# A change to a kernel

A Trainium2 kernel in raw Bass. Each change is traced through the code before it is run; then its result is given, and at the end why.

## The inputs

From the reference program:

~~~python
D_MODEL = 1024
BATCH = 1
SEQ = 256
DEPTH = 2
GRID_W = 64
CTX_LEN = 256
EPS = 1e-6
NEG_INF = -1e30
HEAD_DIM = 64
A_Q_HEADS = 8
A_KV_HEADS = 2
A_GROUP = A_Q_HEADS // A_KV_HEADS
B_Q_HEADS = 8
B_KV_HEADS = 2
B_GROUP = B_Q_HEADS // B_KV_HEADS
WINDOW = 128
Q_BLOCK = 128
BAND_SPAN = Q_BLOCK + 2 * WINDOW
ROPE_THETA = 10000.0
ROPE_PAIRS = HEAD_DIM // 4
A_QD = A_Q_HEADS * HEAD_DIM
A_KVD = A_KV_HEADS * HEAD_DIM
B_QD = B_Q_HEADS * HEAD_DIM
B_KVD = B_KV_HEADS * HEAD_DIM
ATTN_SPLITS = (A_QD, A_QD + A_KVD, A_QD + 2 * A_KVD, A_QD + 2 * A_KVD + B_QD, A_QD + 2 * A_KVD + B_QD + B_KVD)
ATTN_IN_DIM = A_QD + 2 * A_KVD + B_QD + 2 * B_KVD
ATTN_OUT_DIM = A_QD + B_QD
GLA_HEADS = 4
GLA_DK = D_MODEL // (2 * GLA_HEADS)
GLA_DV = D_MODEL // GLA_HEADS
GLA_KD = GLA_HEADS * GLA_DK
GLA_VD = GLA_HEADS * GLA_DV
GLA_RANK = 16
GLA_GATE_NORM = 16.0
GLA_CHUNK = 64
GLA_IN_DIM = 2 * GLA_KD + 2 * GLA_VD + 2 * GLA_RANK
PEER_HEADS = 8
PEER_N_KEYS = 128
PEER_TOPK = 16
def setup_inputs(seed: int = 0) -> dict:
    key = jax.random.key(seed)
    ks = jax.random.split(key, 23)
    def nrm(k, shape, scale):
        return scale * jax.random.normal(k, shape, jnp.float32)
    def gain(k, shape):
        return 1.0 + 0.02 * jax.random.normal(k, shape, jnp.float32)
    return {
        'x': nrm(ks[0], (BATCH, SEQ, D_MODEL), 1.0),
        'c': nrm(ks[1], (BATCH, D_MODEL), 1.0),
        'ctx': nrm(ks[2], (BATCH, CTX_LEN, D_MODEL), 1.0),
        'c_ctx': nrm(ks[3], (D_MODEL,), 1.0),
        'ada_w': nrm(ks[4], (DEPTH, D_MODEL, 6 * D_MODEL), 0.5 * D_MODEL ** -0.5),
        'ada_b': nrm(ks[5], (DEPTH, 6 * D_MODEL), 0.02),
        'norm_mix': gain(ks[6], (DEPTH, D_MODEL)),
        'norm_ffn': gain(ks[7], (DEPTH, D_MODEL)),
        'attn_w_in': nrm(ks[8], (N_EVEN, D_MODEL, ATTN_IN_DIM), D_MODEL ** -0.5),
        'attn_sink': nrm(ks[9], (N_EVEN, A_Q_HEADS), 1.0),
        'attn_q_gain': gain(ks[10], (N_EVEN, HEAD_DIM)),
        'attn_k_gain': gain(ks[11], (N_EVEN, HEAD_DIM)),
        'attn_w_out': nrm(ks[12], (N_EVEN, ATTN_OUT_DIM, D_MODEL), ATTN_OUT_DIM ** -0.5),
        'gla_w_in': nrm(ks[13], (N_ODD, D_MODEL, GLA_IN_DIM), D_MODEL ** -0.5),
        'gla_gate_w': nrm(ks[14], (N_ODD, 2, GLA_RANK, GLA_KD), GLA_RANK ** -0.5),
        'gla_gate_b': nrm(ks[15], (N_ODD, 2, GLA_KD), 0.1),
        'gla_head_gain': gain(ks[16], (N_ODD, GLA_DV)),
        'gla_w_out': nrm(ks[17], (N_ODD, GLA_VD, D_MODEL), GLA_VD ** -0.5),
        'peer_wq': nrm(ks[18], (DEPTH, D_MODEL, PEER_HEADS * PEER_QUERY_DIM), D_MODEL ** -0.5),
        'peer_keys': nrm(ks[19], (DEPTH, PEER_HEADS, 2, PEER_N_KEYS, PEER_HALF), PEER_HALF ** -0.5),
        'peer_u': nrm(ks[20], (DEPTH, PEER_N_EXPERTS, D_MODEL), D_MODEL ** -0.5),
        'peer_v': nrm(ks[21], (DEPTH, PEER_N_EXPERTS, D_MODEL), 1.0),
        'final_norm': gain(ks[22], (D_MODEL,)),
    }
def setup_inputs(seed=0):
    import zlib
    import numpy as np
    out = dict(_drawn_inputs(seed))
    spreads = {}
    factors = {'norm_mix': 3.013,
     'attn_sink': 44.948,
     'attn_q_gain': 6.828,
     'attn_k_gain': 5.751,
     'gla_gate_b': 3.124,
     'gla_head_gain': 13.755,
     'final_norm': 7.668}
    for name, (base, spread) in spreads.items():
        noise = np.random.default_rng([zlib.crc32(name.encode()), seed]).standard_normal(out[name].shape)
        drawn = base * np.exp(spread * noise) if base else spread * noise
        out[name] = jnp.asarray(drawn.astype(out[name].dtype))
    for name, factor in factors.items():
        out[name] = (out[name] * factor).astype(out[name].dtype)
    return out
~~~

## The kernel

This version passes the check below. Parts that the changes do not touch are left out, as marked.

~~~python
from contextlib import ExitStack
import concourse.bass as bass
import numpy as np
from concourse import mybir
F32 = mybir.dt.float32
U32 = mybir.dt.uint32
ALU = mybir.AluOpType
ACT = mybir.ActivationFunctionType
AX_X = mybir.AxisListType.X
P = 128
D = 1024
KC = D // P
SEQ = 256
LAT_TILES = SEQ // P
TILES = 2 * LAT_TILES
WBLK = 512
EPS = 1e-6
LAYERS = 2
SECTIONS = 6
MOD_DIM = SECTIONS * D
HEAD_DIM = 64
GRID_W = 64
ROPE_PAIRS = HEAD_DIM // 4
HEADS_A = 8
ATTN_HEADS = 16
KV_GROUP = 4
ATTN_IN = 1536
ATTN_SCALE = HEAD_DIM**-0.5
B_OFF = 768
WINDOW = 128
GLA_HEADS = 4
DK = 128
DV = 256
KD = GLA_HEADS * DK
VD = GLA_HEADS * DV
RANK = 16
GATE_NORM = 16.0
CHUNK = 64
# ... lines 39 to 45 left out
DIAGS = 4
PROB_BUFS = 4
# ... lines 48 to 60 left out
def shape_constants():
    c = np.zeros((P, C_COLS), np.float32)
    i = np.arange(P)
    same = (i[:, None] // CHUNK) == (i[None, :] // CHUNK)
# ... lines 65 to 69 left out
    for t in range(LAT_TILES):
        query, key = t * P + i[:, None], (1 - t) * P + i[None, :]
# ... lines 72 to 84 left out
def build(nc, x, c, ctx, c_ctx, ada_w, ada_b, norm_mix, norm_ffn, attn_w_in, attn_sink, attn_q_gain,
          attn_k_gain, attn_w_out, gla_w_in, gla_gate_w, gla_gate_b, gla_head_gain, gla_w_out,
          peer_wq, peer_keys, peer_u, peer_v, final_norm, consts, out, stop=99):
    mod_dram = nc.dram_tensor("mod_dram", (2, LAYERS, SECTIONS, D), F32, kind="Internal").ap()
    expert_u = peer_u.rearrange("l e d -> (l e) d")
    expert_v = peer_v.rearrange("l e d -> (l e) d")
    blocks = []
    def stream(name, w, n):
# ... lines 93 to 114 stand in the diff
        def sem(name):
            return es.enter_context(nc.semaphore(name))
        xs = sb("xs", [P, TILES, D])
        wring = sb("wring", [P, WSLOTS, KC, WBLK])
        mod_rows = sb("mod_rows", [P, 2, 2, D])
        gate_rows = sb("gate_rows", [P, 2, D])
# ... lines 121 to 127 left out
        query_w = wring[:, WSLOTS - 1, :, :].rearrange("p k (s n) -> p s k n", s=2)
        bank = [es.enter_context(nc.psum_tensor(f"bank{i}", [P, WBLK], F32)) for i in range(8)]
        def at(start, *dims):
            n = int(np.prod(dims))
            v = work[:, start:start + n]
            if len(dims) == 2:
                return v.rearrange("p (a b) -> p a b", a=dims[0])
            if len(dims) == 3:
# ... lines 136 to 143 stand in the diff
        h = at(16384, TILES, D)
        kdup = at(12288, 2, 4, P)
        swapped = at(13312, 640)
        squares = at(13952, 640)
        qk_gain = at(14592, 2, HEAD_DIM)
        sinks = at(14720, HEADS_A)
# ... lines 150 to 210 left out
        silu_r = mod_rows[:, :, 0, :]
# ... lines 212 to 214 left out
        w_loaded = [sem(f"w_loaded{i}") for i in range(WSLOTS)]
        bank_filled = [sem(f"bank_filled{i}") for i in range(8)]
        bank_drained = [sem(f"bank_drained{i}") for i in range(8)]
# ... lines 218 to 221 left out
        pool_loads = sem("pool_loads")
        stored = sem("stored")
# ... lines 224 to 242 left out
        silu_exp = sem("silu_exp")
        normed_ready = sem("normed_ready")
        sigmoid_ready = sem("sigmoid_ready")
        silu_ready = sem("silu_ready")
        pool_step = sem("pool_step")
        residual_ready = sem("residual_ready")
        gate_loads = sem("gate_loads")
        u_in = [sem(f"u_in{i}") for i in range(RING)]
        v_in = [sem(f"v_in{i}") for i in range(RING)]
        u_free = sem("u_free")
        v_free = sem("v_free")
        y_free = sem("y_free")
        idx_u_ready = sem("idx_u_ready")
# ... lines 256 to 275 left out
        class Steps:
            def __init__(self, eng, done):
                self.eng, self.done, self.base, self.n = eng, done, 0, 0
            def link(self, ins):
                self.n += 1
                ins.then_inc(self.done, 1)
                self.eng.wait_ge(self.done, self.base + self.n)
# ... lines 283 to 291 left out
        turn = {}
        weights_done = {}
        def open_bank(pe, key, b):
            n = uses[b]
            uses[b] += 1
            turn[key] = (b, n)
            if n:
                pe.wait_ge(bank_drained[b], n)
            return bank[b]
        def wait_bank(eng, key):
            b, n = turn[key]
            eng.wait_ge(bank_filled[b], n + 1)
            return b
        def wait_drained(eng, key):
            b, n = turn[key]
            eng.wait_ge(bank_drained[b], n + 1)
        def wait_weights(pe, name, b):
            n = block_at[name, b]
            pe.wait_ge(w_loaded[slot_of[n]], 16 * (load_no[n] + 1))
# ... lines 311 to 317 stand in the diff
        mod_loads = [key_loads[0] + 16, key_loads[0] + 16 * 2]
        gla_loads = mod_loads[1] + 16 * 3
        key_loads[1] = gla_loads + 16 * 2
        final_loads = key_loads[1] + 16
        final_rows = 3 * TILES + LAT_TILES + LAT_TILES
        attn_steps = [(t, hd) for t in range(TILES) for hd in range(ATTN_HEADS)]
# ... lines 324 to 338 left out
        def _(pe):
            count = Count()
            def conditions():
                pe.wait_ge(cond_in_ready, 48)
# ... lines 343 to 358 stand in the diff
                elif name == "oT1":
                    pe.wait_ge(normed_ready, t + 1)
                else:
                    pe.wait_ge(h_ready, count.next("h"))
                for half in range(2):
                    j = (2 * t + half) % 4
                    b = open_bank(pe, (name, t, half), j)
                    for k in range(4):
                        c0 = (4 * half + k) * P
                        mm = pe.transpose(b[:, k * P:(k + 1) * P], src[:, t, c0:c0 + P], ident)
                    mm.then_inc(bank_filled[j], 1)
            def turn_rows(name, src, tiles):
                for t in range(tiles):
                    turn_tile(name, src, t)
                for key in last_four(name, tiles):
                    wait_drained(pe, key)
            def project(name, src, n_cols, tiles_of):
                step = 0
                for n in range(-(-n_cols // WBLK)):
                    cols = min(WBLK, n_cols - n * WBLK)
                    w = wait_weights(pe, name, n)
                    for t in tiles_of(n):
                        j = 4 + step % 2
                        step += 1
                        b = open_bank(pe, (name, n, t), j)
                        for k in range(KC):
# ... lines 385 to 391 stand in the diff
                for t in range(tiles):
                    for n in range(2):
                        b = open_bank(pe, (name, n, t), 4 + n)
                        for k in range(KC):
                            mm = pe.matmul(b[:, :], srcT[:, k, t * P:(t + 1) * P], w[n][:, k, :],
                                           start=(k == 0), stop=(k == KC - 1))
                        mm.then_inc(bank_filled[4 + n], 1)
                        weights_done[name, n] = turn[name, n, t]
# ... lines 400 to 403 left out
            def attention():
                for t in range(TILES):
                    pe.wait_ge(qk_ready, t + 1)
                    for g in range(3):
                        j = (3 * t + g) % 4
                        b = open_bank(pe, ("qkT", t, g), j)
                        for k in range(4):
                            if g < 2:
                                c0 = g * B_OFF + k * P
                                src = proj[:, t, c0:c0 + P]
                            else:
                                src = kdup[:, t % 2, k, :]
                            mm = pe.transpose(b[:, k * P:(k + 1) * P], src, ident)
                        mm.then_inc(bank_filled[j], 1)
                for g in range(8, 3 * TILES):
                    wait_drained(pe, ("qkT", g // 3, g % 3))
                for i in range(len(attn_steps) + 3):
                    if i < len(attn_steps) and i % 2 == 0:
                        for n in range(i, i + 2):
                            t, hd = attn_steps[n]
                            kind, hh = divmod(hd, HEADS_A)
                            rows = slice(HEAD_DIM * (hh % 2), HEAD_DIM * (hh % 2) + HEAD_DIM)
# ... lines 426 to 428 left out
                            pe.matmul(b[:, 0:TILES * P - k0], qkT[rows, kind * 4 + hh // 2, t * P:(t + 1) * P],
                                      qkT[rows, 8 + kind * 2 + hh // KV_GROUP, k0:TILES * P],
                                      start=True, stop=True).then_inc(bank_filled[j], 1)
                    if 2 <= i < len(attn_steps) + 2:
# ... lines 433 to 437 left out
                        for k in range(nk):
                            mm = pe.transpose(b[:, k * P:(k + 1) * P], probs[:, m % PROB_BUFS, k * P:(k + 1) * P], ident)
                        mm.then_inc(bank_filled[j], 1)
                    if i >= 3:
# ... lines 442 to 449 left out
                        for k in range(nk):
                            mm = pe.matmul(b[:, 0:HEAD_DIM], probsT[:, m % PROB_BUFS, k * P:(k + 1) * P],
# ... lines 452 to 454 left out
            def gla():
                pe.wait_ge(pool_loads, gla_loads)
                for d in range(2):
                    b = open_bank(pe, ("gateT", d), d)
                    for t in range(TILES):
                        mm = pe.transpose(b[0:RANK, t * P:(t + 1) * P], gate_low[:, t, d * RANK:(d + 1) * RANK], ident)
# ... lines 461 to 576 left out
            def experts(layer, tiles):
# ... lines 578 to 620 left out
                for key in last_four(f"fT{layer}", tiles):
                    wait_drained(pe, key)
# ... lines 623 to 654 left out
        def _(sp):
            sp.dma_start(cst[:, :], consts).then_inc(cond_in_ready, 16)
            sp.dma_start(cond_in[0:KC, :], c.rearrange("b (k p) -> (b k) p", p=P)).then_inc(cond_in_ready, 16)
            sp.dma_start(cond_in[KC:2 * KC, :], c_ctx.rearrange("(k p) -> k p", p=P)).then_inc(cond_in_ready, 16)
            def load_query(layer, tiles, head, slot):
                src = peer_wq[layer].rearrange("(k p) n -> p k n", p=P)[:, :, bass.ds(head * 2 * P, 2 * P)]
                sp.wait_ge(query_loaded, head * 16 + layer * PEER_HEADS * 16)
                sp.dma_start(query_w[:, slot, :, :], src).then_inc(query_loaded, 16)
# ... lines 663 to 669 stand in the diff
                    if layer + head:
                        sp.wait_ge(query_loaded, 16 * (layer * PEER_HEADS + head))
                    if layer:
                        sp.wait_ge(query_done, base)
                    sp.dma_start(query_w[:, head, :, :], src).then_inc(query_loaded, 16)
                with sp.Fori(1, PEER_HEADS // 2) as pair:
                    for slot in range(2):
                        sp.wait_ge(query_done, pair * (2 * tiles) + (base + (slot - 1) * tiles))
                        load_query(layer, tiles, pair * 2 + slot, slot)
            for n, (name, b, src, cols) in enumerate(blocks):
# ... lines 680 to 682 left out
                if before is not None:
                    j, m = weights_done[blocks[before][0], blocks[before][1]]
                    sp.wait_ge(bank_filled[j], m + 1)
                sp.dma_start(wring[:, slot_of[n], :, 0:cols], src).then_inc(w_loaded[slot_of[n]], 16)
# ... lines 687 to 691 left out
        def _(act):
            steps = Steps(act, act_step)
            count = Count()
            def conditions():
                wait_bank(act, "cond")
                act.activation(cond_tmp, bank[7][:, 0:2 * KC], ACT.Exp, scale=-1.0).then_inc(cond_exp_ready, 1)
            def sum_squares(srcs, junk, n, first=0):
                for i in range(first, first + n):
                    ins = act.activation(junk(i), srcs(i), ACT.Square, accum_out=stat[:, i:i + 1])
                ins.then_inc(sumsq_ready, 1)
# ... lines 702 to 706 left out
            def turn_tile(name, dst, t):
                for half in range(2):
                    b = wait_bank(act, (name, t, half))
                    act.activation(dst[:, 4 * half:4 * half + 4, t * P:(t + 1) * P],
                                   bank[b][:, :].rearrange("p (k n) -> p k n", k=4),
                                   ACT.Copy).then_inc(bank_drained[b], 1)
# ... lines 713 to 722 left out
            def attn_in():
                for n in range(ATTN_IN // WBLK):
                    for t in range(TILES):
                        b = wait_bank(act, ("attn_in", n, t))
# ... lines 727 to 912 left out
        def _(pool):
            steps = Steps(pool, pool_step)
            link = steps.link
            def load(dst, src):
                pool.dma_start(dst, src).then_inc(pool_loads, 16)
            def row(src, n, parts=P):
                return src.rearrange("(a n) -> a n", a=1).to_broadcast((parts, n))
            def modulation(layer, section, conds, gate):
                for cond in range(conds):
                    src = mod_dram[cond, layer, section:section + 2, :].rearrange("a b -> (a b)")
                    load(mod_rows[:, cond, :, :].rearrange("p a b -> p (a b)"), row(src, 2 * D))
                    load(gate_rows[:, cond, :], row(mod_dram[cond, layer, gate, :], D))
            def shift_and_scale(layer, section, cond):
                src = mod_dram[cond, layer, section:section + 2, :].rearrange("a b -> (a b)")
                load(mod_rows[:, cond, :, :].rearrange("p a b -> p (a b)"), row(src, 2 * D))
            def gate(layer, section, cond):
                pool.dma_start(gate_rows[:, cond, :], row(mod_dram[cond, layer, section, :], D)).then_inc(gate_loads, 16)
# ... lines 930 to 936 left out
            def silu():
                pool.wait_ge(pool_loads, gla_loads)
                for t in range(LAT_TILES):
                    e = silu_r[:, t, :]
                    pool.wait_ge(sigmoid_ready, t + 1)
                    link(pool.tensor_tensor(e, e, gla_lat[:, t, 2 * KD + VD:2 * KD + 2 * VD], ALU.mult))
                    heads = e.rearrange("p (h n) -> p h n", h=GLA_HEADS)
                    pool.tensor_tensor(heads, heads, head_gain.unsqueeze(1).to_broadcast([P, GLA_HEADS, DV]),
                                       ALU.mult).then_inc(silu_ready, 1)
            def experts(layer, tiles):
# ... lines 947 to 972 left out
                else:
                    load(mod_rows[:, 0, 0, :], row(final_norm, D))
# ... lines 975 to 979 left out
                n = base + tiles * PEER_HEADS
                pool.wait_ge(idx_v_ready, n)
# ... lines 982 to 1004 stand in the diff
                if end_stage("pool", pool):
                    return
                shift_and_scale(1, 0, 1)
                for cond in range(2):
                    gate(1, 2, cond)
                wait_bank(pool, ("hT1", TILES - 1, 1))
                load(gate_w[0:RANK, :, :], gla_gate_w[0].rearrange("d r n -> r d n"))
                load(gate_bias.rearrange("p a b -> p (a b)"), row(gla_gate_b[0].rearrange("d n -> (d n)"), 2 * KD))
                load(head_gain, row(gla_head_gain[0], DV))
# ... lines 1014 to 1017 left out
                expert_loads(1, 1)
                experts(1, LAT_TILES)
# ... lines 1020 to 1026 stand in the diff
            steps = Steps(dve, dve_step)
            link = steps.link
            count = Count()
            def conditions():
                dve.wait_ge(cond_exp_ready, 1)
                link(dve.tensor_scalar_add(cond_tmp, cond_tmp, 1.0))
                link(dve.reciprocal(cond_tmp, cond_tmp))
# ... lines 1034 to 1050 stand in the diff
                dve.tensor_scalar(stat[:, 8 + first:8 + first + n], stat[:, first:first + n], 1.0 / width, EPS,
                                  ALU.mult, ALU.add).then_inc(mean_ready, 1)
                dve.wait_ge(root_ready, count.next("root"))
                link(dve.reciprocal(stat[:, 24 + first:24 + first + n], stat[:, 16 + first:16 + first + n]))
            def modulate(dst, tiles, loads):
                for t in range(tiles):
                    modulate_tile(dst, t, loads)
            def modulate_tile(dst, t, loads):
                inverse_root(1, D, t)
                cond = t // LAT_TILES
                dve.wait_ge(pool_loads, loads[cond])
                link(dve.scalar_tensor_tensor(dst[:, t, :], xs[:, t, :], stat[:, 24 + t:25 + t],
                                              mod_rows[:, cond, 1, :], ALU.mult, ALU.mult))
                dve.tensor_tensor(dst[:, t, :], dst[:, t, :], mod_rows[:, cond, 0, :],
                                  ALU.add).then_inc(h_ready, 1)
            def rotate(rows, t):
                heads = rows.rearrange("p (h a s r) -> p (h a) s r", h=10, a=2, s=2)
                swap = swapped.rearrange("p (h a s r) -> p (h a) s r", h=10, a=2, s=2)
                for s in range(2):
                    ins = dve.tensor_copy(swap[:, :, s, :], heads[:, :, 1 - s, :])
                link(ins)
                w = HEAD_DIM
                cos = cst[:, C_COS + t * w:C_COS + (t + 1) * w].unsqueeze(1).to_broadcast([P, 10, w])
                sin = cst[:, C_SIN + t * w:C_SIN + (t + 1) * w].unsqueeze(1).to_broadcast([P, 10, w])
                by_head = rows.rearrange("p (h n) -> p h n", h=10)
                sw = swapped.rearrange("p (h n) -> p h n", h=10)
                dve.tensor_tensor(by_head, by_head, cos, ALU.mult)
                link(dve.tensor_tensor(sw, sw, sin, ALU.mult))
# ... lines 1079 to 1085 stand in the diff
                for t in range(TILES):
                    wait_drained(dve, ("attn_in", 2, t))
                    flat = proj[:, t, B_OFF:B_OFF + 640]
                    rows = flat.rearrange("p (h n) -> p h n", h=10)
                    heads = slice(10 * t, 10 * t + 10)
                    link(dve.tensor_tensor(squares, flat, flat, ALU.mult))
                    link(dve.tensor_reduce(qk_stat[:, 0, heads], squares.rearrange("p (h n) -> p h n", h=10),
                                           AX_X, ALU.add))
                    dve.tensor_scalar(qk_stat[:, 1, heads], qk_stat[:, 0, heads], 1.0 / HEAD_DIM, EPS, ALU.mult,
                                      ALU.add).then_inc(mean_ready, 1)
                    dve.wait_ge(root_ready, count.next("root"))
                    link(dve.reciprocal(qk_stat[:, 3, heads], qk_stat[:, 2, heads]))
                    link(dve.tensor_tensor(rows, rows, qk_stat[:, 3, heads].unsqueeze(2).to_broadcast(
                        [P, 10, HEAD_DIM]), ALU.mult))
                    dve.tensor_tensor(rows[:, 0:8, :], rows[:, 0:8, :],
                                      qk_gain[:, 0:1, :].to_broadcast([P, 8, HEAD_DIM]), ALU.mult)
                    link(dve.tensor_tensor(rows[:, 8:10, :], rows[:, 8:10, :],
                                           qk_gain[:, 1:2, :].to_broadcast([P, 2, HEAD_DIM]), ALU.mult))
                    if t < LAT_TILES:
                        rotate(flat, t)
                    if t >= 2:
                        wait_bank(dve, ("qkT", t - 2, 2))
                    for kind in range(2):
                        k0 = kind * B_OFF + 512
                        for kv in range(2):
                            src = proj[:, t, k0 + kv * HEAD_DIM:k0 + (kv + 1) * HEAD_DIM]
# ... lines 1112 to 1117 stand in the diff
                        t, hd = attn_steps[i]
                        nk = TILES if t < LAT_TILES else LAT_TILES
                        st = att_stat[:, i % 4, :]
                        b = wait_bank(dve, ("s", i))
                        if hd < HEADS_A and t < LAT_TILES:
                            cols = bank[b][:, (1 - t) * P:(2 - t) * P]
                            link(dve.tensor_tensor(cols, cols, cst[:, C_BAND + t * P:C_BAND + (t + 1) * P], ALU.add))
                        link(dve.tensor_reduce(st[:, 0:1], bank[b][:, 0:nk * P], AX_X, ALU.max))
                        if hd < HEADS_A:
                            link(dve.tensor_scalar(st[:, 0:1], st[:, 0:1], ATTN_SCALE, sinks[:, hd:hd + 1], ALU.mult,
                                                   ALU.max))
                            dve.tensor_scalar(st[:, 1:2], st[:, 0:1], -1.0, None, ALU.mult).then_inc(att_max, 1)
                        else:
                            dve.tensor_scalar(st[:, 1:2], st[:, 0:1], -ATTN_SCALE, None, ALU.mult).then_inc(att_max, 1)
                    if i >= 3:
# ... lines 1133 to 1141 left out
                        dve.tensor_scalar(h[:, t, hd * HEAD_DIM:(hd + 1) * HEAD_DIM], bank[b][:, 0:HEAD_DIM],
                                          st[:, 2:3], None, ALU.mult).then_inc(bank_drained[b], 1)
            def mix_out(layer, tiles):
                if layer:
                    dve.wait_ge(gate_loads, 16 * 4)
                for t in range(tiles):
                    for n in range(D // WBLK):
                        b = wait_bank(dve, (f"out{layer}", n, t))
                        cols = slice(n * WBLK, (n + 1) * WBLK)
                        link(dve.tensor_tensor(update[:, n, :], bank[b][:, :],
                                               gate_rows[:, t // LAT_TILES, cols], ALU.mult))
                        dve.sem_inc(bank_drained[b], 1)
                        ins = dve.tensor_tensor(xs[:, t, cols], xs[:, t, cols], update[:, n, :], ALU.add)
                    ins.then_inc(residual_ready, 1)
                    modulate_tile(ffn_in, t, [key_loads[layer]] * 2)
            def gla():
                dve.wait_ge(pool_loads, gla_loads)
                ins = dve.memset(att_masked, 0.0)
                link(ins)
                gates = [(d, t) for d in range(2) for t in range(TILES)]
                for n in range(len(gates) + GATE_BUFS):
                    if n >= GATE_BUFS:
# ... lines 1164 to 1166 left out
                        dve.scalar_tensor_tensor(decay, gate_tmp[:, m % GATE_BUFS, :], -1.0 / GATE_NORM, decay,
                                                 ALU.mult, ALU.add).then_inc(decay_ready, 1)
                        dve.wait_ge(decay_ready, m + 1)
                    if n < len(gates):
# ... lines 1171 to 1173 left out
                        dve.tensor_tensor(z, bank[b][:, :], gate_bias[:, d, :], ALU.add).then_inc(bank_drained[b], 1)
# ... lines 1175 to 1178 left out
                for d in range(2):
                    for t in range(TILES):
                        if t < LAT_TILES:
                            q, k = gla_lat[:, t, 0:KD], gla_lat[:, t, KD:2 * KD]
                            dve.wait_ge(exp_ready, count.next("exp"))
                            dve.scalar_tensor_tensor(q_dec[:, t, :], q, DK**-0.5, q_dec[:, t, :], ALU.mult, ALU.mult)
                            wait_drained(dve, ("b", d, t))
                            dve.tensor_tensor(k_inv[:, t, :], k_inv[:, t, :], k, ALU.mult)
                        else:
# ... lines 1188 to 1198 stand in the diff
                        b = wait_bank(dve, ("kv", d, n))
                        new = states[:, hh, slot, :]
                        if hh not in done:
                            ins = dve.tensor_copy(new, bank[b][:, 0:DV])
                        else:
                            tile = chunk // 2 + (LAT_TILES if kind == "ctx" else 0)
                            ins = dve.scalar_tensor_tensor(new, states[:, hh, done[hh], :],
# ... lines 1206 to 1208 left out
                        ins.then_inc(state_ready, 1)
                        dve.wait_ge(state_ready, count.next("state"))
                        dve.sem_inc(bank_drained[b], 1)
                    mask = cst[:, (C_UPPER, C_LOWER)[d]:(C_UPPER, C_LOWER)[d] + P].bitcast(U32)
                    for i in range(len(gla_jobs) + 1):
                        if i < len(gla_jobs):
# ... lines 1215 to 1217 left out
                            dve.copy_predicated(att_masked[:, 2 * d + i % 2, :], mask,
                                                bank[b][:, 0:P]).then_inc(masked_ready, 1)
                            dve.wait_ge(masked_ready, count.next("masked"))
                            dve.sem_inc(bank_drained[b], 1)
                        if i >= 1:
# ... lines 1223 to 1225 left out
                            b = wait_bank(dve, ("go", d, m))
                            if d == 0:
                                ins = dve.tensor_copy(o, bank[b][:, 0:DV])
# ... lines 1229 to 1234 stand in the diff
                    for hh in range(GLA_HEADS):
                        o = gla_o[:, t, hh * DV:(hh + 1) * DV]
                        j = 24 + t * GLA_HEADS + hh
                        ins = dve.scalar_tensor_tensor(o, o, stat[:, j:j + 1], silu_r[:, t, hh * DV:(hh + 1) * DV],
                                                       ALU.mult, ALU.mult)
                    ins.then_inc(normed_ready, 1)
            def largest(values, at_u, src, rest):
# ... lines 1242 to 1260 left out
            def route_best(g, par, layer):
                largest(best[:, par, :], best_at_u, sums, rest_sums)
                dve.tensor_scalar(neg_best[:, par:par + 1], best[:, par, 0:1], -1.0, None, ALU.mult).then_inc(best_ready, 1)
# ... lines 1264 to 1285 left out
            def weigh(g, par):
# ... lines 1287 to 1289 left out
                dve.scalar_tensor_tensor(pick_weight[:, par, :], act_gelu[:, par, :], gate_sum[:, par:par + 1],
                                         gate_num[:, par, :], ALU.mult, ALU.mult).then_inc(weight_ready, 1)
            def add_y(tile, g, par):
                dve.wait_ge(v_free, g * TOPK + (TOPK + RING))
                for half in range(2):
                    cols = slice(half * WBLK, (half + 1) * WBLK)
                    b = bank[2 * par + half]
                    link(dve.tensor_tensor(b[:, :], b[:, :], gate_rows[:, tile // LAT_TILES, cols], ALU.mult))
                    rows = xs[:, tile, cols]
                    ins = dve.tensor_tensor(rows, rows, b[:, :], ALU.add)
                    if half == 0:
                        link(ins)
                ins.then_inc(y_free, 1)
            def body(head, t, base, layer, tiles, prev, done, nxt):
                g, par = head * tiles + (base + t), t % 2
                for k in range(TOPK):
                    dve.wait_ge(u_in[k % RING], g * 32 + 16 * (k // RING + 1))
                    dve.tensor_tensor_reduce(u_rows[:, k % RING, :], u_rows[:, k % RING, :], ffn_in[:, t, :], 1.0, 0.0,
                                             ALU.mult, ALU.add, act_raw[:, par, k:k + 1]).then_inc(u_free, 1)
# ... lines 1309 to 1350 left out
            def final():
                inverse_root(LAT_TILES, D)
                dve.wait_ge(pool_loads, final_loads)
                for t in range(LAT_TILES):
                    dve.scalar_tensor_tensor(ffn_in[:, t, :], xs[:, t, :], stat[:, 24 + t:25 + t],
# ... lines 1356 to 1364 stand in the diff
                experts(0, TILES)
                if end_stage("dve", dve):
                    return
# ... lines 1368 to 1379 left out
def kernel(**inputs):
# ... lines 1381 to 1387 left out
    for name, a in arrays.items():
        args.append(nc.dram_tensor(name, a.shape, mybir.dt.from_np(a.dtype), kind="ExternalInput").ap())
    args.append(nc.dram_tensor("out", (1, SEQ, D), F32, kind="ExternalOutput").ap())
# ... lines 1391 to 1393 left out
~~~

## The check

Each version is built for the chip and then run in the instruction-level simulator with its race detector on. The run must end, and the outputs must be finite and agree with the reference within bounds. A version can fail by a data race, a semaphore race, a deadlock, NaN or inf, wrong values, a read of memory that it has not written, or a refusal by the build. The simulator fills memory that was never written with NaN and refuses most reads of bytes that still belong to an earlier tile.

## Change 1, to the kernel above

~~~diff
--- before.py
+++ after.py
@@ -93,22 +93,39 @@
         for b in range(-(-n // WBLK)):
             cols = min(WBLK, n - b * WBLK)
             blocks.append((name, b, w.rearrange("(k p) n -> p k n", p=P)[:, :, b * WBLK:b * WBLK + cols], cols))
-    for layer in range(LAYERS):
-        stream(f"ada{layer}", ada_w[layer], MOD_DIM)
+    stream("ada0", ada_w[0], MOD_DIM)
     stream("attn_in", attn_w_in[0], ATTN_IN)
+    stream("ada1", ada_w[1], MOD_DIM)
+    n_ada = MOD_DIM // WBLK
+    n_in = ATTN_IN // WBLK
+    first, late = blocks[:n_ada], blocks[n_ada + n_in:]
+    loads, uses_end = list(first), list(first)
+    for n in range(n_in):
+        own = blocks[n_ada + n]
+        others = late[n * TILES:(n + 1) * TILES]
+        loads += [own] + others
+        uses_end += others[:-1] + [own] + others[-1:]
+    blocks = loads
+    n_early = len(blocks)
     stream("out0", attn_w_out[0], D)
     stream("gla_in", gla_w_in[0], GLA_IN)
     stream("out1", gla_w_out[0], D)
+    uses_end += blocks[n_early:]
     block_at = {(name, b): n for n, (name, b, _, _) in enumerate(blocks)}
+    ends = {(name, b): n for n, (name, b, _, _) in enumerate(uses_end)}
     WSLOTS = 3
     slot_of, load_no, slot_before = [], [], []
-    n_ada = LAYERS * MOD_DIM // WBLK
-    for n in range(len(blocks)):
-        slot = n % WSLOTS if n < n_ada else (n - n_ada) % (WSLOTS - 1)
-        same = [m for m in range(n) if slot_of[m] == slot]
+    held_by = [None] * WSLOTS
+    loads_of = [0] * WSLOTS
+    for n, (name, b, _, _) in enumerate(blocks):
+        slots = range(WSLOTS if n < n_early else WSLOTS - 1)
+        slot = min(slots, key=lambda i: -1 if held_by[i] is None else ends[blocks[held_by[i]][0:2]])
         slot_of.append(slot)
-        load_no.append(len(same))
-        slot_before.append(same[-1] if same else None)
+        load_no.append(loads_of[slot])
+        slot_before.append(held_by[slot])
+        loads_of[slot] += 1
+        held_by[slot] = n
+    last_in_query_slot = blocks[held_by[WSLOTS - 1]][0:2]
     with ExitStack() as es:
         def sb(name, shape, dt=F32):
             return es.enter_context(nc.sbuf_tensor(name, shape, dt))
@@ -136,8 +153,8 @@
                 return v.rearrange("p (a b c) -> p a b c", a=dims[0], b=dims[1])
             return v
         ident = cst[:, C_IDENT:C_IDENT + P]
-        mods = at(0, LAYERS * MOD_DIM)
-        norm_gains = at(12288, 4, D)
+        mods = [at(9216, MOD_DIM // WBLK, P), at(26160, MOD_DIM // WBLK, P)]
+        norm_gains = at(24768, 2, LAYERS * 2, P)
         proj = at(0, TILES, ATTN_IN)
         qkT = at(6144, 12, TILES * P)
         hT = at(12288, KC, TILES * P)
@@ -311,7 +328,7 @@
             return wring[:, slot_of[n], :, :]
         def last_four(name, tiles):
             return [(name, t, half) for t in range(tiles - 2, tiles) for half in range(2)]
-        cond_loads = 16 * 5
+        cond_loads = 16 * (4 * 2 * 2 + 2)
         first_loads = cond_loads + 16 * 4
         attn_loads = first_loads + 16 * 3
         key_loads = [attn_loads + 16 * 3, 0]
@@ -343,16 +360,19 @@
                 b = open_bank(pe, "cond", 7)
                 pe.transpose(b[:, 0:2 * KC], cond_in[0:2 * KC, :], ident[0:2 * KC, 0:2 * KC]).then_inc(bank_filled[7], 1)
                 pe.wait_ge(cond_ready, 1)
+                for n in range(MOD_DIM // WBLK):
+                    modulation_block(0, n)
+            def modulation_block(layer, n):
                 cond = cond_act.rearrange("p (c k) -> p k c", c=2)
-                for layer in range(LAYERS):
-                    for n in range(MOD_DIM // WBLK):
-                        w = wait_weights(pe, f"ada{layer}", n)
-                        j = n % 4
-                        b = open_bank(pe, ("ada", layer, n), j)
-                        for k in range(KC):
-                            mm = pe.matmul(b[0:2, :], cond[:, k, :], w[:, k, :], start=(k == 0), stop=(k == KC - 1))
-                        mm.then_inc(bank_filled[j], 1)
-                        weights_done[f"ada{layer}", n] = turn["ada", layer, n]
+                w = wait_weights(pe, f"ada{layer}", n)
+                b = open_bank(pe, ("ada", layer, n), n % 4)
+                for k in range(KC):
+                    for j in range(4):
+                        mm = pe.matmul(b[32 * j:32 * j + 2, 0:P], cond[:, k, :], w[:, k, j * P:(j + 1) * P],
+                                       start=(k == 0), stop=(k == KC - 1), skip_group_check=True,
+                                       tile_position=(0, 32 * j))
+                mm.then_inc(bank_filled[n % 4], 1)
+                weights_done[f"ada{layer}", n] = turn["ada", layer, n]
             def turn_tile(name, src, t):
                 if name == "oT0":
                     wait_drained(pe, ("o", (t + 1) * ATTN_HEADS - 1))
@@ -385,7 +405,10 @@
                             mm = pe.matmul(b[:, 0:cols], src[:, k, t * P:(t + 1) * P], w[:, k, 0:cols],
                                            start=(k == 0), stop=(k == KC - 1))
                         mm.then_inc(bank_filled[j], 1)
-                    weights_done[name, n] = turn[name, n, t]
+                        if t == tiles_of(n)[-1]:
+                            weights_done[name, n] = turn[name, n, t]
+                        if name == "attn_in":
+                            modulation_block(1, n * TILES + t)
             def mix_out(layer, tiles, srcT):
                 name = f"out{layer}"
                 w = [wait_weights(pe, name, n) for n in range(2)]
@@ -663,7 +686,7 @@
             def queries(layer, tiles):
                 base = layer * GATHER_LAYER_STEPS
                 if layer == 0:
-                    j, m = weights_done[blocks[n_ada - 1][0], blocks[n_ada - 1][1]]
+                    j, m = weights_done[last_in_query_slot]
                     sp.wait_ge(bank_filled[j], m + 1)
                 for head in range(2):
                     src = peer_wq[layer].rearrange("(k p) n -> p k n", p=P)[:, :, head * 2 * P:(head + 1) * 2 * P]
@@ -982,23 +1005,27 @@
                 for k in range(TOPK):
                     gather_v(n - 1, 1, k)
             def program():
-                load(mods[0:2, :], row(ada_b.rearrange("l n -> (l n)"), LAYERS * MOD_DIM, 2))
-                load(norm_gains[0:2, 0:2, :].rearrange("p a b -> p (a b)"),
-                     row(norm_mix.rearrange("l n -> (l n)"), LAYERS * D, 2))
-                load(norm_gains[0:2, 2:4, :].rearrange("p a b -> p (a b)"),
-                     row(norm_ffn.rearrange("l n -> (l n)"), LAYERS * D, 2))
+                for j in range(4):
+                    rows = slice(32 * j, 32 * j + 2)
+                    for layer in range(LAYERS):
+                        src = ada_b[layer].rearrange("(n j i) -> j n i", j=4, i=P)[j:j + 1]
+                        load(mods[layer][rows, :, :], src.to_broadcast((2, MOD_DIM // WBLK, P)))
+                    for which, gains in enumerate((norm_mix, norm_ffn)):
+                        src = gains.rearrange("l (m j i) -> j (l m) i", j=4, i=P)[j:j + 1]
+                        load(norm_gains[rows, which, :, :], src.to_broadcast((2, LAYERS * 2, P)))
                 load(xs[:, 0:LAT_TILES, :], x[0].rearrange("(t p) d -> p t d", p=P))
                 load(xs[:, LAT_TILES:TILES, :], ctx[0].rearrange("(t p) d -> p t d", p=P))
                 for layer in range(LAYERS):
                     pool.wait_ge(mods_ready, layer + 1)
-                    pool.dma_start(mod_dram[:, layer, :, :].rearrange("c s d -> c (s d)"),
-                                   mods[0:2, layer * MOD_DIM:(layer + 1) * MOD_DIM]).then_inc(stored, 16)
-                    pool.wait_ge(stored, 16 * (layer + 1))
+                    for j in range(4):
+                        dst = mod_dram[:, layer, :, :].rearrange("c s (m j i) -> j c (s m) i", j=4, i=P)[j]
+                        pool.dma_start(dst, mods[layer][32 * j:32 * j + 2, :, :]).then_inc(stored, 16)
+                    pool.wait_ge(stored, 64 * (layer + 1))
                     if layer == 0:
                         modulation(0, 0, 2, 2)
-                load(qk_gain[:, 0, :], row(attn_q_gain[0], HEAD_DIM))
-                load(qk_gain[:, 1, :], row(attn_k_gain[0], HEAD_DIM))
-                load(sinks, row(attn_sink[0], HEADS_A))
+                        load(qk_gain[:, 0, :], row(attn_q_gain[0], HEAD_DIM))
+                        load(qk_gain[:, 1, :], row(attn_k_gain[0], HEAD_DIM))
+                        load(sinks, row(attn_sink[0], HEADS_A))
                 wait_bank(pool, ("pT", len(attn_steps) - 1))
                 expert_loads(0, 2)
                 experts(0, TILES)
@@ -1020,7 +1047,7 @@
                 end_stage("pool", pool)
                 pool.wait_ge(h_ready, final_rows)
                 pool.dma_start(out[0].rearrange("(t p) d -> p t d", p=P), ffn_in[:, 0:LAT_TILES, :]).then_inc(stored, 16)
-                pool.wait_ge(stored, 16 * (LAYERS + 1))
+                pool.wait_ge(stored, 64 * LAYERS + 16)
             program()
         @block.vector
         def _(dve):
@@ -1034,17 +1061,24 @@
                 dve.tensor_tensor(cond_act, bank[7][:, 0:2 * KC], cond_tmp, ALU.mult).then_inc(cond_ready, 1)
                 dve.wait_ge(cond_ready, 1)
                 dve.sem_inc(bank_drained[7], 1)
-            def modulation(layer):
+            def add_bias(layer, first, end):
                 dve.wait_ge(pool_loads, cond_loads)
-                for n in range(MOD_DIM // WBLK):
+                for n in range(first, end):
                     b = wait_bank(dve, ("ada", layer, n))
-                    cols = mods[0:2, layer * MOD_DIM + n * WBLK:layer * MOD_DIM + (n + 1) * WBLK]
-                    dve.tensor_tensor(cols, bank[b][0:2, :], cols, ALU.add).then_inc(bank_drained[b], 1)
+                    for j in range(4):
+                        rows = mods[layer][32 * j:32 * j + 2, n, :]
+                        ins = dve.tensor_tensor(rows, bank[b][32 * j:32 * j + 2, 0:P], rows, ALU.add)
+                    ins.then_inc(bank_drained[b], 1)
                     wait_drained(dve, ("ada", layer, n))
-                for section, gains in ((1, 0), (4, 2)):
-                    c0 = layer * MOD_DIM + section * D
-                    link(dve.scalar_tensor_tensor(mods[0:2, c0:c0 + D], mods[0:2, c0:c0 + D], 1.0,
-                                                  norm_gains[0:2, gains + layer, :], ALU.add, ALU.mult))
+            def scale_gains(layer):
+                for section, gains in ((1, 0), (4, 1)):
+                    for j in range(4):
+                        rows = slice(32 * j, 32 * j + 2)
+                        scale = mods[layer][rows, 2 * section:2 * section + 2, :]
+                        ins = dve.scalar_tensor_tensor(scale, scale, 1.0,
+                                                       norm_gains[rows, gains, 2 * layer:2 * layer + 2, :],
+                                                       ALU.add, ALU.mult)
+                link(ins)
                 dve.sem_inc(mods_ready, 1)
             def inverse_root(n, width, first=0):
                 dve.wait_ge(sumsq_ready, count.next("sumsq"))
@@ -1079,7 +1113,7 @@
                 link(dve.tensor_tensor(by_head, by_head, sw, ALU.add))
             def queries_and_keys():
                 dve.wait_ge(pool_loads, attn_loads)
-                dve.wait_ge(stored, 16 * LAYERS)
+                add_bias(1, 0, 2 * TILES)
                 for t in range(LAT_TILES):
                     wait_drained(dve, ("attn_in", 1, t))
                     rotate(proj[:, t, 0:640], t)
@@ -1112,6 +1146,8 @@
                             ins = dve.tensor_copy(kdup[:, t % 2, 2 * kind + kv, :].rearrange("p (a b) -> p a b", a=2),
                                                   src.unsqueeze(1).to_broadcast([P, 2, HEAD_DIM]))
                     ins.then_inc(qk_ready, 1)
+                    add_bias(1, 2 * TILES + t, 2 * TILES + t + 1)
+                scale_gains(1)
             def attention():
                 for i in range(len(attn_steps) + 3):
                     if i < len(attn_steps):
@@ -1188,11 +1224,6 @@
                             k = gla_ctx[:, t - LAT_TILES, 0:KD]
                         wait_drained(dve, ("rest", d, t))
                         dve.tensor_tensor(k_end[:, t, :], k_end[:, t, :], k, ALU.mult).then_inc(keyed_ready, 1)
-                    if d == 0:
-                        for t in range(LAT_TILES):
-                            dve.wait_ge(silu_exp, t + 1)
-                            link(dve.tensor_scalar_add(silu_r[:, t, :], silu_r[:, t, :], 1.0))
-                            dve.reciprocal(silu_r[:, t, :], silu_r[:, t, :]).then_inc(sigmoid_ready, 1)
                     wait_drained(dve, ("end", d))
                     done = {}
                     for n, (hh, kind, chunk, slot) in enumerate(gla_updates(d)):
@@ -1229,6 +1260,11 @@
                             else:
                                 ins = dve.tensor_tensor(o, bank[b][:, 0:DV], o, ALU.add)
                             ins.then_inc(bank_drained[b], 1)
+                    if d == 0:
+                        for t in range(LAT_TILES):
+                            dve.wait_ge(silu_exp, t + 1)
+                            link(dve.tensor_scalar_add(silu_r[:, t, :], silu_r[:, t, :], 1.0))
+                            dve.reciprocal(silu_r[:, t, :], silu_r[:, t, :]).then_inc(sigmoid_ready, 1)
                 dve.wait_ge(silu_ready, LAT_TILES)
                 for t in range(LAT_TILES):
                     inverse_root(GLA_HEADS, DV, t * GLA_HEADS)
@@ -1356,9 +1392,9 @@
                                              mod_rows[:, 0, 0, :], ALU.mult, ALU.mult).then_inc(h_ready, 1)
             def program():
                 conditions()
-                modulation(0)
+                add_bias(0, 0, MOD_DIM // WBLK)
+                scale_gains(0)
                 modulate(h, TILES, [first_loads] * 2)
-                modulation(1)
                 queries_and_keys()
                 attention()
                 mix_out(0, TILES)
~~~

### Trace

1. The hunks in order.
- Block list: attn_in and ada1 blocks interleaved; slots of `wring` chosen by earliest end; `w_loaded`, `weights_done` affected.
- Work layout: `mods` becomes two views at 9216 and 26160; `norm_gains` moves to 24768.
- `cond_loads` becomes 16 × 18.
- PE `modulation_block`: four column tiles at partitions 0/32/64/96, banks n%4.
- `project`: `modulation_block(1, n * TILES + t)` after each attn_in tile.
- SP queries: `last_in_query_slot`.
- Pool: quartered bias and gain loads, quartered stores (64 per layer), attention gain loads moved up; final `stored` wait.
- DVE: `add_bias`, `scale_gains`; the `stored` wait removed; `add_bias` calls in `queries_and_keys`.
- DVE gla: the silu block moves after the job loop.
- DVE program: layer 1 modulation leaves it.

2. Weight slots. Loads are ada0 0..11, then attn_in 0, ada1 0..3, attn_in 1, ada1 4..7, attn_in 2, ada1 8..11. PE uses attn_in 0, then ada1 0, 1, 2 between its tiles, and finishes attn_in 0 before ada1 3. `uses_end` holds ada1 0, 1, 2, attn_in 0, ada1 3, the same order. With three slots, attn_in 0 stays while ada1 0, 1 fill the other two; ada1 2 evicts ada1 0, the earliest end. For attn_in 1 the holders are attn_in 0, ada1 2 and ada1 3, and ada1 2 is evicted. The SP queue is in the order PE first needs the blocks, so each load waits only on earlier work. No cycle arises here.

3. Column tiles. Block n is 512 wide; j selects 128 columns. Output is `b[32 * j:32 * j + 2, 0:P]`, 128 fp32 = 512 bytes, inside one bank. Do the interleaved groups clear one another with `start`? The Trainium skill's PSUM page says the clear covers the bank × the 32-partition quadrants written, and groups in different quadrants are independent. Each j has its own quadrant. PE completes matmuls in order, so the increment on k=7, j=3 covers all four. Closed.

4. Index map. Bias column n·512 + j·128 + i goes to row group j, index n, i. 6144 = 12·4·128. Section 1 is n = 2, 3 and section 4 is n = 8, 9, matching `2 * section:2 * section + 2`. Gain column m·512 + j·128 + i of layer l sits at 2l + m. The stores use the same split, and s, m merge because the strides are 1024 and 512. Values agree.

5. Load counts. Per j: two biases and two gains, 4 × 4 = 16, plus two xs loads: 18, equal to `16 * (4 * 2 * 2 + 2)`. Then modulation(0) gives four and the gains three, as `first_loads` and `attn_loads` say. Stores reach 128, then 144 with the output. Counts agree.

6. Space. `mods[0]` is 9216..10752, inside `qkT` (6144..12288). Is its store finished before qkT is written? Pool waits `stored` at 64 before loading mod_rows, and DVE `modulate` waits `first_loads` before h_ready. Every qkT transpose lies after that. `mods[1]` at 26160..27696 and `norm_gains` at 24768..25792 avoid `proj`, `qkT` and `h`; the other occupants and the size of `work` are in lines left out.

7. Bank traffic, first trips. PE does ada1 m on bank m%4 after attn_in (m//4, m%4). DVE enters `queries_and_keys` and runs `add_bias(1, 0, 2 * TILES)`, that is m = 0..7. PE's ada1 4 on bank 0 needs ada1 0 drained, which this call supplies. PE's ada1 8..11 on banks 0..3 need only ada1 4..7 drained, also supplied. The projection finishes.

8. Bank traffic at the change-over. PE then runs `attention()`: `j = (3 * t + g) % 4`, so qkT (0,0), (0,1), (0,2) open banks 0, 1, 2. Their previous users are ada1 8, 9, 10. Does DVE drain those in time? The added line `add_bias(1, 2 * TILES + t, 2 * TILES + t + 1)` stands inside the tile loop, after `ins.then_inc(qk_ready, 1)`: ada1 8 after tile 0, ada1 9 after tile 1, ada1 10 after tile 2.

9. DVE tile 2 by hand. Before the kdup copies stands `if t >= 2: wait_bank(dve, ("qkT", t - 2, 2))`, at t = 2 a wait for qkT (0,2). The uses of bank 2 before it: ada0 2, 6, 10 (three); the layer 0 transposes with (2t+half)%4 = 2, at t = 1 and t = 3 with half 0 (two); ada1 2, 6, 10 (three). That is eight, so `open_bank` for qkT (0,2) waits `bank_drained[2]` ≥ 8, and DVE waits `bank_filled[2]` ≥ 9. Drains available: three, two, and ada1 2 and 6, seven in all. The eighth is the drain of ada1 10, issued by DVE only after tile 2's qk_ready. DVE waits for PE's fill and PE waits for DVE's drain.

10. Can another engine break it? Only `add_bias` drains an ada bank, and ACT drains qkT banks only after their fill. DVE's queue is FIFO, so the later drain cannot pass the wait. For banks 0 and 1 the drains after tiles 0 and 1 come before the wait, so qkT (0,0) and (0,1) proceed; bank 2 alone closes the cycle.

11. The silu block after the d = 0 job loop still signals `sigmoid_ready` before DVE waits `silu_ready`, so Pool is served. The final consumers are unchanged.

12. Weighing: steps 8 to 10 give a cycle independent of timing, between DVE at tile 2 of `queries_and_keys` and PE at qkT (0,2). The unseen overlap in step 6 is only possible; every other checked place closes. The forecast is a hang in layer 0 attention.

Verdict before the run: it deadlocks (chance of passing: 3 in 100).

### Result

The version failed with a semaphore race.

~~~text
SemaphoreRace: Activation (I-4954) waits for semaphore $123 pool_loads >= 352, which can be met by Pool (I-6764) (incremented it to 16), Pool (I-6765) (incremented it to 32), Pool (I-6766) (incremented it to 48), Pool (I-6767) (incremented it to 64), Pool (I-6768) (incremented it to 80), Pool (I-6769) (incremented it to 96), Pool (I-6770) (incremented it to 112), Pool (I-6771) (incremented it to 128), Pool (I-6772) (incremented it to 144), Pool (I-6773) (incremented it to 160), Pool (I-6774) (incremented it to 176), Pool (I-6775) (incremented it to 192), Pool (I-6776) (incremented it to 208), Pool (I-6777) (incremented it to 224), Pool (I-6778) (incremented it to 240), Pool (I-6779) (incremented it to 256), Pool (I-6780) (incremented it to 272), Pool (I-6781) (incremented it to 288), Pool (I-6788) (incremented it to 304), Pool (I-6789) (incremented it to 320), Pool (I-6790) (incremented 
~~~

## Trying a fix

The message, cut inside its list, says that Activation's wait `pool_loads >= 352` can be met by a wrong set of increments. The wait itself is left out, but 352 is `first_loads`: 18 loads make 288, and `modulation(0, 0, 2, 2)` adds four. The change moved the `qk_gain` and `sinks` loads directly behind those four. They formerly followed the `mods_ready` wait for layer 1, hence DVE's `first_loads` wait. All seven DMAs can now overlap, so a gain's increment can replace a modulation row's. Pool must complete 352 before issuing the gains. Moving them back behind `mods_ready` 2 would deadlock with DVE's `attn_loads` wait. DVE's wait in `modulate_tile` has the same slip and cure. Separately, steps 8 to 10 show a real bank cycle, so `add_bias` moves before the `qkT` wait.

~~~diff
--- before.py
+++ after.py
@@ -1024,4 +1024,5 @@
                     if layer == 0:
                         modulation(0, 0, 2, 2)
+                        pool.wait_ge(pool_loads, first_loads)
                         load(qk_gain[:, 0, :], row(attn_q_gain[0], HEAD_DIM))
                         load(qk_gain[:, 1, :], row(attn_k_gain[0], HEAD_DIM))
@@ -1120,4 +1121,5 @@
                 for t in range(TILES):
                     wait_drained(dve, ("attn_in", 2, t))
+                    add_bias(1, 2 * TILES + t, 2 * TILES + t + 1)
                     flat = proj[:, t, B_OFF:B_OFF + 640]
                     rows = flat.rearrange("p (h n) -> p h n", h=10)
@@ -1147,5 +1149,4 @@
                                                   src.unsqueeze(1).to_broadcast([P, 2, HEAD_DIM]))
                     ins.then_inc(qk_ready, 1)
-                    add_bias(1, 2 * TILES + t, 2 * TILES + t + 1)
                 scale_gains(1)
             def attention():
~~~

Pool's wait puts the three gain increments after all 22 that 352 counts; 400 stays the total for `attn_loads`. Draining ada1 10 and 11 before the `qkT` waits lets PE open banks 2 and 3, and those blocks need only drains already supplied. No count or buffer changes. The remaining risk lies in left-out lines: another occupant of the new `mods[1]` range, or a wait with an old `stored` count. A pass is more likely than not. Chance of passing: 75 in 100.

The patched version passed the check.

The pass confirms both mends together: the added wait orders the three gain loads after the counted ones, and `add_bias` now precedes the `qkT` wait. Neither hunk ran alone, so the bank cycle was never seen in a run; nor was the patched version run on a chip. "Pool must complete 352" is too strong: a separate semaphore would also do, and would keep the overlap with the modulation loads that this wait gives up.

## Why change 1 failed

A wait for at least a count is safe from an uncounted increment that is ordered after the wait or after the counted increments. The Trainium skill's DMA page adds that DMAs in flight on one semaphore can fill each other's count, so a chip could read stale modulation rows (not run). The second fault's rule: an engine that is to drain a bank has to do so before it waits on that bank's next fill, or on any fill that PE issues behind it.

The trace in hindsight. Step 5 went wrong. It wrote "Then modulation(0) gives four and the gains three" and closed with "Counts agree". It checked totals only, and a total does not show that the increments beyond a wait's count are ordered after that wait or after the increments that it counts. Step 1 named the move of the gain loads, and no step asked what order it removed. Step 12's "every other checked place closes" fell with it.

The cycle of steps 8 to 10 recounts correctly: bank 2 has eight earlier uses and seven drains when DVE waits for `("qkT", 0, 2)`. No run shows it, since the race was reported first. The patched version does not have it: `add_bias(1, 2 * TILES + t, 2 * TILES + t + 1)` now stands right after the `("attn_in", 2, t)` wait. The verdict named only that hang because step 5 had missed the race. Step 10's "bank 2 alone closes the cycle" holds for tile 2 only: at tile 3 DVE waits for `("qkT", 1, 2)`, PE fills that only after qkT (1,0) on bank 3, and change 1 drains ada1 11 from bank 3 after tile 3. The moved `add_bias` removes that cycle too.

To carry over. When DMA loads move earlier on a shared semaphore, check every wait for a smaller count: each load that can be in flight beyond that count must be ordered after the wait or after the loads that it counts, or have its own semaphore.
